# A change to a kernel

A Trainium2 kernel in raw Bass. Each change is traced through the code before it is run; then its result is given, and at the end why.

## The inputs

From the reference program:

~~~python
D_MODEL = 1024
BATCH = 1
SEQ = 256
DEPTH = 2
GRID_W = 64
CTX_LEN = 256
HEAD_DIM = 64
D_CONV = 512
CONV_K = 31
NA_HEADS = 8
NA_MAX_ROWS = 8
NA_COLS = 16
WA_HEADS = 8
WA_KV_HEADS = 2
WA_WINDOW = 128
WA_BLOCK = 128
ROPE_BASE = 10000.0
EPS = 1e-6
D_NA = NA_HEADS * HEAD_DIM
D_WA = WA_HEADS * HEAD_DIM
D_WA_KV = WA_KV_HEADS * HEAD_DIM
SPLIT_SIZES = (2 * D_CONV, D_CONV, D_NA, D_NA, D_NA, D_NA, D_WA, D_WA_KV, D_WA_KV, D_WA, 3 * D_MODEL)
D_IN = sum(SPLIT_SIZES)
SPLIT_POINTS = tuple(int(v) for v in np.cumsum(SPLIT_SIZES)[:-1])
SPLIT_STARTS = (0,) + SPLIT_POINTS
NSA_HEADS = 8
NSA_GROUPS = 2
CMP_BLOCK = 32
CMP_STRIDE = 16
CMP_HIDDEN = 256
SEL_BLOCK = 64
SEL_TOPK = 8
NSA_WINDOW = 512
SWA_HEADS = 8
SWA_GROUPS = 2
SWA_WINDOW = 128
FOX_HEADS = 8
FOX_GATE_BIAS = 3.0
Q_BLOCK = 128
REL_BUCKETS = 32
REL_MAX_DIST = 128
D_FF = 2816
N_BRANCH = 3
LN_EPS = 1e-5
DN_ALPHA = (2 * DEPTH) ** 0.25
DN_BETA = (8 * DEPTH) ** -0.25
W_A = NSA_HEADS * HEAD_DIM
def setup_inputs(seed=0):
    out = dict(first_inputs(seed))
    for name, value in second_inputs(seed + 1).items():
        if name != "x":
            out[name + "_2"] = value
    return out
def setup_inputs(seed=0):
    import zlib
    import numpy as np
    out = dict(_drawn_inputs(seed))
    spreads = {}
    factors = {'ctx': 3.548,
     'norm_g': 8.0,
     'b_ada': 5.718,
     'conv_b': 8.0,
     'cln_g': 8.0,
     'cln_b': 8.0,
     'na_q_norm': 8.0,
     'na_k_norm': 8.0,
     'na_rpb': 8.0,
     'wa_q_norm': 8.0,
     'wa_k_norm': 8.0,
     'wa_sink': 8.0,
     'cmp_pe_k_2': 8.0,
     'cmp_pe_v_2': 7.578,
     'cmp_k_w1_2': 3.358,
     'cmp_k_w2_2': 3.446,
     'swa_sinks_2': 8.0,
     'fox_b_f_2': 64.0,
     'b_gate_2': 64.0}
    for name, (base, spread) in spreads.items():
        noise = np.random.default_rng([zlib.crc32(name.encode()), seed]).standard_normal(out[name].shape)
        drawn = base * np.exp(spread * noise) if base else spread * noise
        out[name] = jnp.asarray(drawn.astype(out[name].dtype))
    for name, factor in factors.items():
        out[name] = (out[name] * factor).astype(out[name].dtype)
    return out
~~~

## The kernel

This version passes the check below. Parts that the changes do not touch are left out, as marked.

~~~python
from contextlib import ExitStack
import numpy as np
import concourse.bass as bass
from concourse import mybir
F32 = mybir.dt.float32
F32R = mybir.dt.float32r
ALU = mybir.AluOpType
ACT = mybir.ActivationFunctionType
AX = mybir.AxisListType
P = 128
D = 1024
KT = D // P
S = 256
# ... lines 14 to 17 left out
CONV_K = 31
PAD = CONV_K // 2
# ... lines 20 to 73 left out
LN_AND_EXP = "natural_log_exp_and_others"
# ... lines 75 to 77 left out
        self.sem, self.n = sem, 0
def build(nc, wstream, xT, ctxT, cT, consts, vecs, rpb, rel, out):
    ctx = ExitStack()
    with ctx:
        names = {}
        def sb(name, shape, dt=F32, stack=ctx, side="left"):
# ... lines 84 to 86 left out
            return stack.enter_context(nc.sbuf_tensor(name, shape, dt, side=side))
# ... lines 88 to 110 left out
        chunk_done = count("chunk_done")
        acc_free = count("acc_free")
        loaded = count("loaded")
        step = count("step")
        read = count("read")
# ... lines 116 to 119 left out
        conv_step = count("conv_step")
# ... lines 121 to 149 left out
        g0 = [0]
# ... lines 151 to 158 left out
        def round_next(act, i, s):
            c = g0[0] + s + 1
            act.wait_ge(landed[c % 2].sem, 16 * (c // 2 + i + 1))
            if c > 1 or not isinstance(i, int) or i:
                act.wait_ge(chunk_done.sem, c - 1 + 2 * i)
# ... lines 164 to 199 left out
        def acc(s, n, at=0):
            a = 2048 * ((g0[0] + s) % 2) + at
            return psum[:, a:a + n]
# ... lines 203 to 212 left out
        def pe_columns(pe, i, s, hi, lo, tok, kt=KT, before=None, out=None, half_read=None):
# ... lines 214 to 228 left out
            mm.then_inc(chunk_done.sem, 1)
        def pe_side_by_side(pe, hi, lo, before, tok=S):
# ... lines 231 to 237 left out
            mm.then_inc(chunk_done.sem, 1)
        def pe_in_parts(pe, j, hi, lo, before, out):
# ... lines 240 to 248 left out
            mm.then_inc(chunk_done.sem, 1)
        def pe_rows(pe, i, s, tok, cols):
# ... lines 251 to 262 left out
            mm.then_inc(chunk_done.sem, 1)
        def pe_stacked(pe, i, s, o, both, first, last):
# ... lines 265 to 271 left out
            mm.then_inc(chunk_done.sem, 1)
# ... lines 273 to 322 left out
        def scales_of(dve, layer, mod, after):
            dve.wait_ge(modulated.sem, after)
            dve.scalar_tensor_tensor(out=scales[:], in0=mod[:, KT:2 * KT, :], scalar=1.0,
                                     in1=par(layer, "norm_g").unsqueeze(2).to_broadcast([P, KT, 2]),
                                     op0=ALU.add, op1=ALU.mult)
        def mod_stage(mod, rows, tables):
            r0, lb, t0, m0 = rooted.n, loaded.n, rows_turned.n, modulated.n
            with nc.Block() as block:
                @block.sync
                def _(sp):
                    sp.wait_ge(read.sem, read.n + 2)
# ... lines 334 to 336 left out
                def _(pe):
                    turn_rows(pe, rows, 2 * KT, 0)
                    pe.matmul(psum[0:2 * HEADS, 2048:2048 + 511], tables[0][:], tables[1][:], start=True, stop=True
                              ).then_inc(read.sem, 1)
                @block.scalar
                def _(act):
                    inverse_root(act, psum[:, 1024:1024 + 2 * S], rs[:], eps_col, r0)
                    act.wait_ge(read.sem, read.n + 1)
                    act.activation(tables[2][:], psum[0:2 * HEADS, 2048:2048 + 511], ACT.Copy).then_inc(read.sem, 1)
                @block.vector
                def _(dve):
                    modulation(dve, mod[:, 0:2 * KT, :], par(0, "b_ada")[:, 0:2 * KT], 0, t0 + 1, m0)
                    for source, by, o in (("wa_sink", -1.0, "wa_minus_sink"), ("sinks", -1.0, "minus_sinks"),
                                          ("b_gate", 0.5, "half_b_gate")):
                        dve.tensor_scalar(vec[:, :, slice(*VECS[o])], vec[:, :, slice(*VECS[source])], by,
                                          None, ALU.mult)
# ... lines 353 to 356 left out
            read.n += 2
            loaded.n += 16
        def ada_stage(rows, scratch, tables):
# ... lines 360 to 363 left out
            with nc.Block() as block:
# ... lines 365 to 381 left out
                def _(pe):
# ... lines 383 to 389 left out
                    for j in range(n):
                        pe_acc(pe, j // 2, j % 2)
                        pe_stacked(pe, j // 2, j % 2, acc(j % 2, 256)[0:4], lambda k: c_both[:, k, :], True, True)
# ... lines 393 to 397 left out
                def _(act):
                    act.preload_act_table_set(LN_AND_EXP)
                    for j in range(n):
                        i, s = j // 2, j % 2
                        round_next(act, i, s)
                        act.wait_ge(chunk_done.sem, g0[0] + s + 1 + 2 * i)
                        act.activation(columns(rows, 2 * i + s, 256), acc(s, 256)[0:4, :], ACT.Copy
# ... lines 405 to 427 left out
        def model_norm(mod, scales, scratch):
# ... lines 429 to 441 left out
            def dve_steps(dve):
                for n in range(KT + 3):
                    if n < KT:
                        dve.tensor_tensor(scratch(n), x[:, n, :], rs[:], ALU.mult).then_inc(scaled_x.sem, 1)
# ... lines 446 to 456 left out
        class Moments:
# ... lines 458 to 488 left out
            def act(self, act, c):
                act.preload_act_table_set(LN_AND_EXP)
                if self.more:
                    act.wait_ge(landed[c % 2].sem, 16 * (c // 2 + 1))
                    act.wait_ge(chunk_done.sem, c - 1)
# ... lines 494 to 507 left out
        def layer_norm(layer, which):
# ... lines 509 to 521 left out
            def dve_steps(dve):
                dve.wait_ge(rooted.sem, r0)
                for n in range(KT + 2):
                    if n < KT:
                        dve.scalar_tensor_tensor(out=src(n), in0=src(n), scalar=gains[:, n:n + 1], in1=rs[:, 0:S],
                                                 op0=ALU.mult, op1=ALU.mult).then_inc(scaled_x.sem, 1)
# ... lines 528 to 550 left out
        class Attention:
# ... lines 552 to 634 left out
            def dve(self, dve, t):
# ... lines 636 to 660 left out
                if t < self.U:
# ... lines 662 to 664 left out
                    if "sink" in u:
                        dve.scalar_tensor_tensor(out=g, in0=m, scalar=-1.0, in1=u["minus_sink"], op0=ALU.mult,
                                                 op1=ALU.min).then_inc(shift.sem, 1)
                    else:
                        dve.tensor_scalar(g, m, u.get("floor", -3e38), -1.0, ALU.max, ALU.mult
                                          ).then_inc(shift.sem, 1)
                if 0 <= v < self.U:
                    n, gate = self.steps[v]["n"], self.steps[v].get("gate")
                    dve.wait_ge(small.sem, self.at(small, v))
                    for half in range(2):
                        p = self.prob[:, v % self.PROBS, half, 0:n]
                        o = dve.tensor_scalar(p, p, self.fac[:, v % 3, half:half + 1], gate and gate[half], ALU.mult,
                                              ALU.mult if gate else ALU.bypass)
# ... lines 678 to 685 left out
                elif v in self.ends:
# ... lines 687 to 726 left out
        def merge_stage(layer, branches, taps_left, y, sg, prod, op_hi, op_lo, tok, take_out, halves):
# ... lines 728 to 760 left out
                                  ).then_inc(lower.sem, 1)
            def chunk(kind, b, i):
                return g0[0] + seq.index((kind, b, i))
# ... lines 764 to 772 stand in the diff
                return 2048 * ((g0[0] + k) % 2)
            def out_of(j, n, at=0):
                a = side(number[j]) + at
                return psum[:, a:a + n]
# ... lines 777 to 790 left out
            def rounds(act, j):
                def half(k, h):
                    c = g0[0] + k
                    if h:
                        act.wait_ge(chunk_done.sem, c - 1)
# ... lines 796 to 802 left out
            with nc.Block() as block:
# ... lines 804 to 815 left out
                def _(pe):
# ... lines 817 to 822 left out
                    for j, (kind, b, i) in enumerate(seq):
                        k = number.get(j)
                        if kind == "ada":
# ... lines 826 to 828 left out
                            continue
# ... lines 830 to 833 left out
                        if k == 4:
                            pe.wait_ge(conv_step.sem, taps_left.c0 + all_taps)
                            sum_tiles(3, lambda k: conv[:, k, 0:tok])
                        elif k == 7:
                            pe.wait_ge(centred.sem, c0 + 4)
                        elif k == 8:
                            sum_tiles(8, lambda k: squares[:, k, :], lambda k: pe.wait_ge(squared.sem, q0 + k + 1))
                        elif k == 12:
# ... lines 842 to 852 left out
                        elif kind == "out":
# ... lines 854 to 876 left out
                def _(act):
# ... lines 878 to 880 left out
                    for j, (kind, b, i) in enumerate(seq):
                        rounds(act, j)
                        k = number.get(j)
                        if kind == "ada":
                            if i == gates:
                                act.wait_ge(rows_turned.sem, t0 + 1)
                            act.wait_ge(chunk_done.sem, g0[0] + j + 1)
# ... lines 888 to 891 left out
                            continue
                        if later and kind == "out":
# ... lines 894 to 896 left out
                            else:
                                act.preload_act_table_set(LN_AND_EXP)
                        if (kind, i) == ("merge", 0):
                            if b:
                                act.wait_ge(chunk_done.sem, chunk("proj", b - 1, 1) + 1)
# ... lines 902 to 908 left out
                        if kind in ("gate", "merge"):
                            act.wait_ge(chunk_done.sem, g0[0] + j + 1)
# ... lines 911 to 918 left out
                        elif kind == "merge":
                            act.activation(sg[:, 2 * (i % 2):2 * (i % 2) + 2, 0:tok],
                                           out_of(j, 2 * tok).rearrange("p (m t) -> p m t", m=2),
                                           ACT.Sigmoid).then_inc(acc_free.sem, 1)
                        elif (kind, b, i) == ("proj", 2, 1):
                            act.wait_ge(chunk_done.sem, g0[0] + j)
                            for part, m in enumerate((slice(0, 4), slice(4, 6), slice(6, 8))):
                                act.wait_ge(added.sem, adds(2, 1 if part else 0, max(part - 1, 0) if part else 1))
                                act.activation(x_hi[:, m, 0:tok], y[:, m, 0:tok], ACT.Copy).then_inc(upper.sem, 1)
                        if k == 5:
                            for k in range(4):
# ... lines 930 to 935 stand in the diff
                            for k in range(4):
                                act.wait_ge(scaled_x.sem, s0 + k + 1)
                                act.activation(conv[:, k, 0:tok], conv[:, k, 0:tok], ACT.Silu, scale=gains[:, k:k + 1],
# ... lines 939 to 947 left out
                def _(dve):
# ... lines 949 to 952 left out
                    inner = 0
                    for j, (kind, b, i) in enumerate(seq):
                        rests(dve, j)
# ... lines 956 to 961 stand in the diff
                                     (mods[1][:], par(1, "b_ada")))[which]
                            modulation(dve, o, of, side(k - 1) + 1024, t0 + which + 1, o0 + 2 * which)
                            if which:
# ... lines 965 to 973 left out
                        if kind == "gate":
# ... lines 975 to 978 left out
                            dve.tensor_tensor(branches[b][:, m, 0:tok], branches[b][:, m, 0:tok], prod[:, m, 0:tok],
                                              ALU.mult).then_inc(mixed.sem, 1)
# ... lines 981 to 987 left out
                        if kind == "proj":
# ... lines 989 to 991 left out
                            dve.wait_ge(chunk_done.sem, g0[0] + j + 1)
                            if b:
                                dve.wait_ge(mixed.sem, m0 + 2 * b + 2)
                            for piece in range(2):
# ... lines 996 to 1000 left out
                                dve.tensor_tensor(prod[:, m, 0:tok] if b else dest, a, sg[:, m, 0:tok], ALU.mult
# ... lines 1002 to 1008 left out
                                else:
                                    dve.wait_ge(parted.sem, parted.n + inner)
                                dve.tensor_tensor(dest, dest, prod[:, m, 0:tok], ALU.add).then_inc(added.sem, 1)
# ... lines 1012 to 1020 stand in the diff
                                                  ).then_inc(centred.sem, 1)
                        elif k == 9:
                            dve.wait_ge(rooted.sem, r0 + 2)
                            for k in range(4):
                                dve.tensor_tensor(conv[:, k, 0:tok], conv[:, k, 0:tok], rs[:, 0:tok], ALU.mult
# ... lines 1026 to 1065 left out
        def block1(layer):
            tok = 2 * S if layer == 0 else S
            sets = tok // S
            with ExitStack() as st:
                conv_out = sb("conv_out", [P, 4, tok], stack=st)
                if layer == 0:
                    at = NA_COLS + 256
                    last_pad = x[:].rearrange("p k t -> p (k t)")[:, at:at + 2 * (S + 2 * PAD)
                                                                  ].rearrange("p (w t) -> p w t", w=2)
                else:
                    last_pad = sb("last_pad", [P, 2, S + 2 * PAD], stack=st, side="right")[:]
                nq = sb("nq", [P, 4, tok], stack=st)
                wq = sb("wq", [P, 4, tok], stack=st)
                with ExitStack() as st5:
# ... lines 1080 to 1092 left out
                    cpad = sb("cpad", [P, 3, 2, S + 2 * PAD], stack=st5, side="right")
# ... lines 1094 to 1097 left out
                    pads = [*(cpad[:, ct] for ct in range(3)), last_pad]
                    conv = Conv(layer, tok, pads, conv_out)
                    with ExitStack() as st3:
                        glu_gate = sb("glu_gate", [P, 4, 2 * S], stack=st3)
                        glu_stage(layer, pads, glu_gate, tok, model_norm(mods[layer], scales, scratch_of_x), na_bias)
                        qkv_stage(layer, tok, conv, nq, nk, nv, wq, wk, wv, glu_gate, st3)
                    attend_both(layer, tok, conv, nq, nk, nv, na_bias, wq, wk, wv)
                with ExitStack() as st2:
# ... lines 1106 to 1111 left out
                    def take_out(dve, j, i, out):
                        dve.wait_ge(chunk_done.sem, g0[0] + j + 1)
                        if layer == 0 and i == 0:
                            dve.wait_ge(stored.sem, stored.n + 32)
                        for m in range(2):
                            for w in range(sets):
                                xs = x[:, 2 * i + m, w * S:w * S + S]
                                dve.scalar_tensor_tensor(
                                    out=xs, in0=out(m, w),
                                    scalar=mods[layer][:, 2 * KT + 2 * i + m, w:w + 1], in1=xs, op0=ALU.mult, op1=ALU.add
                                ).then_inc((acc_free if (m, w) == (1, sets - 1) else parted).sem, 1)
                    merge_stage(layer, (nq, wq, conv_out), conv, y, sg, prod, op_hi, op_lo, tok, take_out,
                                layer == DEPTH - 1)
                    parted.n += OUT_CHUNKS * (2 * sets - 1)
                    stored.n += 0 if layer else 32
        def glu_stage(layer, pads, glu_gate, tok, norm, na_bias):
            sets = tok // S
# ... lines 1129 to 1132 left out
            with nc.Block() as block:
# ... lines 1134 to 1163 left out
                @block.scalar
                def _(act):
                    norm.act(act)
# ... lines 1167 to 1172 stand in the diff
                            wide = acc(j % 2, 1024 if j == 0 else 2 * tok).rearrange("p (m t) -> p m t", m=2)
                            for m in range(2):
                                o = act.activation(pads[2 * j + m][:, 0:sets, PAD:PAD + S],
                                                   wide[:, m, 0:tok].rearrange("p (w t) -> p w t", w=sets), ACT.Copy)
                                o.then_inc((gpart, acc_free)[m].sem, 1)
                        else:
                            act.activation(glu_gate[:, 2 * j - 4:2 * j - 2, 0:tok],
                                           a.rearrange("p (m t) -> p m t", m=2), ACT.Sigmoid
                                           ).then_inc(acc_free.sem, 1)
                @block.gpsimd
                def _(pool):
                    norm.pool(pool)
                    for pad in pads:
                        pool.memset(pad[:, :, 0:PAD], 0.0)
                        pool.memset(pad[:, :, PAD + S:], 0.0)
                @block.vector
                def _(dve):
                    norm.dve(dve)
# ... lines 1191 to 1202 stand in the diff
                                o = na_bias[:, 6 * GRID_W * h:6 * GRID_W * (h + 1)]
                                dve.tensor_tensor(
                                    o.rearrange("p (e c) -> p e c", c=GRID_W),
                                    psum[:, bank[h]:bank[h] + 6 * GRID_W].rearrange("p (e c) -> p e c", c=GRID_W),
                                    const("na_mask").unsqueeze(1).to_broadcast([P, 6, GRID_W]), ALU.add
                                    ).then_inc(hpart.sem, 1)
                        if j == 2:
                            dve.memset(na_bias[:, NA_COLS:], 0.0)
# ... lines 1211 to 1219 stand in the diff
            def __init__(self, layer, tok, pads, out):
                self.tok, self.pads, self.out = tok, pads, out
                self.w, self.b = par(layer, "conv_w"), par(layer, "conv_b")
                self.order = [(ct, k) for k in range(CONV_K) for ct in range(3)] + [(3, k) for k in range(CONV_K)]
                self.here, self.late = self.HERE[layer], len(self.order) - self.LATER[layer]
                self.c0 = conv_step.n
                conv_step.n += len(self.order)
            def taps(self, dve, first, end):
                sets = self.tok // S
                for c in range(first, end):
                    ct, k = self.order[c]
                    src = self.pads[ct][:, 0:sets, k:k + S]
                    o = self.out[:, ct, 0:self.tok].rearrange("p (w t) -> p w t", w=sets)
                    wc = self.w[:, ct * CONV_K + k:ct * CONV_K + k + 1]
                    if k == 0:
                        dve.tensor_scalar(o, src, wc, self.b[:, ct:ct + 1], ALU.mult, ALU.add
                                          ).then_inc(conv_step.sem, 1)
                    else:
                        dve.wait_ge(conv_step.sem, self.c0 + c - (2 if ct < 3 else 0))
                        dve.scalar_tensor_tensor(out=o, in0=src, scalar=wc, in1=o, op0=ALU.mult, op1=ALU.add
                                                 ).then_inc(conv_step.sem, 1)
        def qkv_stage(layer, tok, conv, nq, nk, nv, wq, wk, wv, tmp, st):
            sets = tok // S
# ... lines 1243 to 1245 left out
            plan = [(1, 2 * S, nk[:, 0:2, :]), (1, 2 * S, nk[:, 2:4, :]), (3, 2 * S, wk_once[:]),
# ... lines 1247 to 1249 left out
            tiles = [o.shape[1] for _, _, o in plan]
            KEYS = 2
            wv_features = sb("wv_features", [P, 2 * S], stack=st)
            turned_values = psum[:, 2048 * ((g0[0] + KEYS) % 2) + 1536:2048 * ((g0[0] + KEYS) % 2) + 2048]
            n = QKV_CHUNKS
# ... lines 1255 to 1261 stand in the diff
            b0 = doubled.n
            def spare(e, k):
                a = 2048 * ((g0[0] + e) % 2) + 1024
                return psum[:, a:a + k]
            def squares_of(e):
                return tmp[:, 2 * (e % 2):2 * (e % 2) + tiles[e], 0:plan[e][1]]
            with nc.Block() as block:
# ... lines 1269 to 1279 left out
                def _(pe):
                    def mean_squares(e):
                        t = plan[e][1]
# ... lines 1283 to 1289 left out
                        for m in range(tiles[e]):
# ... lines 1291 to 1293 left out
                    def turn(e):
                        pe.wait_ge(normed.sem, n0 + e + 1)
                        for m in range(tiles[e]):
                            mm = pe.matmul(spare(e, 512)[:, m * S:m * S + S], const("rotate"),
                                           plan[e][2][:, m, 0:S], start=True, stop=True)
                        mm.then_inc(rotated.sem, 1)
                    for j, (gain, t, o) in enumerate(plan):
# ... lines 1301 to 1310 left out
                                                  const("ident"))
                            mm.then_inc(values_turned.sem, 1)
                        if j - 2 in turns:
# ... lines 1314 to 1319 stand in the diff
                        if gain is None:
                            a = acc(j % 2, 1024).rearrange("p (t c) -> p t c", t=4)
                            act.activation(o, a, ACT.Copy).then_inc(acc_free.sem, 1)
                        else:
                            a = acc(j % 2, tiles[j] * t).rearrange("p (m t) -> p m t", m=tiles[j])
# ... lines 1325 to 1331 stand in the diff
                                act.wait_ge(normed.sem, n0 + j - 1)
                            act.activation(squares_of(j), a, ACT.Square).then_inc(acc_free.sem, 1)
                        e = j - 1
                        if 0 <= e < normal:
                            act.wait_ge(step.sem, b + e + 1)
                            t = plan[e][1]
                            inverse_root(act, spare(e, tiles[e] * t).rearrange("p (m t) -> p m t", m=tiles[e]),
# ... lines 1339 to 1344 left out
                def _(dve):
                    first = VECS["na_q"][0]
                    for a in (0, 2):
                        dve.tensor_scalar(gains[:, a:a + 1], vec[:, layer, first + a:first + a + 1], DH ** -0.5,
# ... lines 1349 to 1354 stand in the diff
                            m = turns.index(j - 3)
                            dve.wait_ge(rotated.sem, t0 + m + 1)
                            if m:
                                dve.wait_ge(finished.sem, c0 + m)
                            k = tiles[j - 3]
                            dve.tensor_tensor(sines[:, 0:k], spare(j - 3, k * S).rearrange("p (m t) -> p m t", m=k),
                                              const("sin").unsqueeze(1).to_broadcast([P, k, S]), ALU.mult
                                              ).then_inc(sined.sem, 1)
                        conv.taps(dve, cuts[j], cuts[j + 1])
                @block.gpsimd
                def _(pool):
                    def norm(e):
                        pool.wait_ge(gpart.sem, w0 + e + 1)
                        pool.wait_ge(rooted.sem, r0 + 2 * e + 2)
                        o = plan[e][2]
                        pool.tensor_tensor(o, o, squares_of(e), ALU.mult).then_inc(normed.sem, 1)
                    def cosine(e):
                        pool.wait_ge(rotated.sem, t0 + turns.index(e) + 1)
                        q = plan[e][2][:, :, 0:S]
                        pool.tensor_tensor(q, q, const("cos").unsqueeze(1).to_broadcast([P, tiles[e], S]), ALU.mult
                                           ).then_inc(cosined.sem, 1)
                    def finish(e):
# ... lines 1377 to 1379 left out
                        q = plan[e][2][:, :, 0:S]
                        pool.tensor_tensor(q, q, sines[:, 0:tiles[e]], ALU.add).then_inc(finished.sem, 1)
# ... lines 1382 to 1394 left out
            step.n += normal
            rooted.n += 2 * normal
            gpart.n += normal
# ... lines 1398 to 1404 stand in the diff
            used(n)
        def before_zeros(t, at, zeros):
            return bass.AP(t.tensor, t.offset + at, [list(t.ap[0]), [zeros - at, 2], [1, 256]])
# ... lines 1408 to 1422 left out
        def attend_both(layer, tok, conv, nq, nk, nv, na_bias, wq, wk, wv):
            with ExitStack() as st:
# ... lines 1425 to 1432 left out
                with nc.Block() as block:
# ... lines 1434 to 1438 left out
                    def _(dve):
                        cuts = [conv.here + (conv.late - conv.here) * t // a.U for t in range(a.U + 1)]
                        for t in range(a.length):
                            a.dve(dve, t)
                            if t < a.U:
                                conv.taps(dve, cuts[t], cuts[t + 1])
# ... lines 1445 to 1489 left out
        def ffn_stage(layer, norm, more=True, bias=None):
# ... lines 1491 to 1495 left out
            d0, v0 = tile_done.n, updated.n
            r0, h0, l0, x0 = read.n, upper.n, lower.n, affine.n
            with ExitStack() as st:
# ... lines 1499 to 1513 left out
                with nc.Block() as block:
# ... lines 1515 to 1520 left out
                    def _(pe):
# ... lines 1522 to 1530 left out
                        def last_chunk(i, s):
# ... lines 1532 to 1534 left out
                            for m in order:
# ... lines 1536 to 1540 left out
                                mm.then_inc((chunk_done if m == order[-1] else tile_done).sem, 1)
                        def chunk(i, s, start):
# ... lines 1543 to 1556 left out
                            mm.then_inc(chunk_done.sem, 1)
# ... lines 1558 to 1566 left out
                    def _(act):
                        if norm:
                            norm.act(act)
                        def chunk(i, s):
                            if not (norm and first(i, s)):
                                round_next(act, i, s)
                            act.wait_ge(chunk_done.sem, g0[0] + s + 1 + 2 * i)
                            act.wait_ge(acc_free.sem, g0[0] + s - 1 + 2 * i)
                            act.activation(gate[:, s, :], acc(s, S), ACT.Silu).then_inc(read.sem, 1)
# ... lines 1576 to 1583 left out
                    def _(dve):
                        if norm:
                            norm.dve(dve)
                        def chunk(i, s):
                            if not (norm and first(i, s)):
                                rest_next(dve, i, s)
                            dve.wait_ge(read.sem, r0 + s + 1 + 2 * i)
                            dve.wait_ge(lower.sem, l0 + s - 1 + 2 * i)
                            up_at = 512 if norm and first(i, s) else S
                            dve.scalar_tensor_tensor(out=hid[:, s, :], in0=acc(s, S, up_at), scalar=0.5,
                                                     in1=gate[:, s, :], op0=ALU.mult, op1=ALU.mult
# ... lines 1595 to 1600 left out
                        for n, m in enumerate(order):
                            if n < KT - 1:
                                dve.wait_ge(tile_done.sem, d0 + n + 1)
                            else:
                                dve.wait_ge(chunk_done.sem, g0[0] + up + down)
                            o = dve.scalar_tensor_tensor(out=x[:, m, 0:S], in0=x[:, m, 0:S], scalar=DN_ALPHA,
                                                         in1=psum[:, 512 * m:512 * m + S], op0=ALU.mult, op1=ALU.add)
# ... lines 1608 to 1627 left out
            read.n += up
# ... lines 1629 to 1685 left out
        def pe_half_columns(pe, j, half, hi, lo, kt, place, middle, before=None):
# ... lines 1687 to 1698 left out
        def pe_half_rows(pe, j, t, cols, middle):
# ... lines 1700 to 1702 left out
            o = acc(j, cols, t * 256)
# ... lines 1704 to 1725 left out
        def act_woven(act, a, items, extra, half_chunk):
            pending = None
            for what, j, half in items:
# ... lines 1729 to 1734 left out
                elif what == "extra":
# ... lines 1736 to 1745 left out
        def round_ahead(act, j, half):
            c = g0[0] + j + 1
            if half == 0:
                act.wait_ge(landed[c % 2].sem, 16 * (c // 2 + 1))
                act.wait_ge(chunk_done.sem, c - 1)
            round_half(act, c, 0, half)
        def attend_and_project(a, forget, plan):
            n = len(plan)
            u0, c0, d0 = upper.n, copied.n, doubled.n
            halves = [j for j, (kind, _, _) in enumerate(plan) if kind in ("kk", "kd")]
# ... lines 1756 to 1759 left out
            def result(j):
                return acc(j, 512).rearrange("p (m t) -> p m t", m=2)
            with nc.Block() as block:
                @block.sync
                def _(sp):
                    for j in range(n):
                        load_one(sp, j // 2, j % 2)
                        if j == KEYS + 2:
# ... lines 1768 to 1770 left out
                            for part in plan[KEYS][1]:
# ... lines 1772 to 1774 left out
                    sp.wait_ge(doubled.sem, d0 + 64)
                @block.tensor
                def _(pe):
                    hi, lo = model_operand(S)
                    split = SplitSteps(pe, a)
                    for what, j, half in items:
                        if what == "step":
                            split.step(j)
                        elif what == "extra":
                            forget.pe(pe, j)
                        elif (j, half) != (KEYS, 1):
                            kind, o, _ = plan[j]
                            if kind == "r":
                                mm = pe_half_rows(pe, j, half, o.shape[2], split.rest)
                            else:
                                mm = pe_half_columns(pe, j, half, hi, lo, KT, lambda m: acc(j, S, S * m), split.rest)
                            if half or j == KEYS:
                                mm.then_inc(chunk_done.sem, 1)
                @block.scalar
                def _(act):
                    def take(j):
                        kind, o, scale = plan[j]
                        act.wait_ge(chunk_done.sem, g0[0] + j + 1)
# ... lines 1798 to 1800 left out
                        elif kind == "kd":
                            for g, (r, done) in enumerate(((low, copied), (high, upper))):
                                act.activation(o[0][r, g, :], acc(j, S)[r], ACT.Copy).then_inc(done.sem, 1)
# ... lines 1804 to 1812 left out
                def _(dve):
                    def take(j):
                        kind, o, scale = plan[j]
                        if kind == "kk":
                            dve.wait_ge(upper.sem, u0 + halves.index(j) + 1)
                            dve.scalar_tensor_tensor(out=o[1], in0=result(j), scalar=scale, in1=o[0].bitcast(F32),
                                                     op0=ALU.mult, op1=ALU.subtract).then_inc(acc_free.sem, 1)
                        elif kind == "kd":
                            dve.wait_ge(upper.sem, u0 + halves.index(j) + 1)
                            dve.wait_ge(copied.sem, c0 + 1)
                            for g, (r, done) in enumerate(((low, copied), (high, acc_free))):
                                dve.tensor_tensor(o[1][r, g, :], acc(j, S)[r], o[0][r, g, :].bitcast(F32),
                                                  ALU.subtract).then_inc(done.sem, 1)
                    for what, j, half in items:
                        if what == "step":
                            a.dve(dve, j)
                        elif what == "extra":
# ... lines 1830 to 1840 left out
        def attend_and_merge(a, branches, y, sg, prod, bias, moments):
# ... lines 1842 to 1853 left out
            def projected(j, piece):
                return psum[:, 512:1024] if piece else acc(j, 512)
            def adds(b, h, piece):
                return a0 + 4 * (b - 1) + 2 * h + piece + 1
            with nc.Block() as block:
# ... lines 1859 to 1862 left out
                def _(pe):
                    hi, lo = model_operand(S)
                    split = SplitSteps(pe, a)
                    for what, j, half in items:
                        if what == "step":
                            split.step(j)
                            continue
# ... lines 1870 to 1891 left out
                        if half:
                            mm.then_inc(chunk_done.sem, 1)
# ... lines 1894 to 1897 left out
                def _(act):
                    def y_upper(m):
                        act.activation(x_hi[:, m, 0:S], y[:, m, :], ACT.Copy, scale=0.5).then_inc(upper.sem, 1)
                    def take(j):
                        kind, b, i = seq[j]
                        if kind == "merge":
                            act.wait_ge(chunk_done.sem, g0[0] + j + 1)
# ... lines 1905 to 1915 left out
                    def half_chunk(j, half):
# ... lines 1917 to 1919 left out
                        if (j, half) == (last_proj, 1):
                            act.wait_ge(chunk_done.sem, g0[0] + j)
# ... lines 1922 to 1926 left out
                def _(dve):
# ... lines 1928 to 1932 left out
                    def take(j):
                        kind, b, i = seq[j]
                        if kind == "out":
                            xs = x[:, 2 * i:2 * i + 2, 0:S]
                            dve.wait_ge(chunk_done.sem, g0[0] + j + 1)
                            dve.scalar_tensor_tensor(out=xs, in0=xs, scalar=DN_ALPHA,
                                                     in1=acc(j, 2048 if i == 0 else 2 * S).rearrange(
                                                         "p (m t) -> p m t", m=2)[:, :, 0:S],
                                                     op0=ALU.mult, op1=ALU.add).then_inc(acc_free.sem, 1)
# ... lines 1942 to 1947 left out
                        dve.wait_ge(chunk_done.sem, g0[0] + j + 1)
                        for piece in range(2):
# ... lines 1950 to 1953 left out
                            dve.scalar_tensor_tensor(
                                out=prod[:, m, :] if b else dest, in0=sg[:, m, :], scalar=1.0,
                                in1=projected(j, piece).rearrange("p (m t) -> p m t", m=2), op0=ALU.add,
                                op1=ALU.mult).then_inc((parted, acc_free)[piece].sem, 1)
# ... lines 1958 to 1979 left out
                    for m in range(2):
                        xs = x[:, KT - 2 + m, 0:S]
                        dve.wait_ge(*((tile_done.sem, tile_done.n + 1), (chunk_done.sem, g0[0] + n))[m])
                        dve.scalar_tensor_tensor(out=xs, in0=xs, scalar=DN_ALPHA, in1=acc(n - 1, S, 512 * m),
                                                 op0=ALU.mult, op1=ALU.add).then_inc((updated, acc_free)[m].sem, 1)
# ... lines 1985 to 1996 left out
        def project_and_compress(layer, plan, norm, kkc, vc, v_b, gates, st):
# ... lines 1998 to 2007 left out
            c0, d0, s0 = copied.n, doubled.n, stored.n
# ... lines 2009 to 2014 left out
            with nc.Block() as block:
# ... lines 2016 to 2069 left out
                def _(act):
                    norm.act(act)
                    for j, (kind, o, scale) in enumerate(plan):
                        if j:
                            round_next(act, j // 2, j % 2)
                        act.wait_ge(chunk_done.sem, g0[0] + j + 1)
# ... lines 2076 to 2086 left out
                        if j == 4:
                            act.wait_ge(read.sem, rb + 16)
# ... lines 2089 to 2093 left out
                    for j in range(m):
# ... lines 2095 to 2098 left out
                        if j % 2:
                            act.wait_ge(chunk_done.sem, g0[0] + n + j + 1)
# ... lines 2101 to 2109 left out
                def _(dve):
                    def flatten(which):
                        dve.wait_ge(doubled.sem, d0 + 32)
                        for w in which:
                            pe_ = par(layer, "pe_k" if w < 2 else "pe_v")
                            for a in range(2):
                                r = slice(a * DH, a * DH + DH)
                                for half in range(2):
# ... lines 2118 to 2120 left out
                                    dve.tensor_tensor(flat[r, w, tp, :], src,
                                                      pe_[r, tp].unsqueeze(2).to_broadcast([DH, 8, NC_CMP]), ALU.add
                                                      ).then_inc(read.sem, 1)
# ... lines 2124 to 2134 left out
                    for j in range(n + m):
                        if j:
                            rest_next(dve, j // 2, j % 2)
                        if j in halves:
                            _, o, scale = plan[j]
                            dve.wait_ge(upper.sem, u0 + halves.index(j) + 1)
                            if plan[j][0] == "kk":
                                dve.scalar_tensor_tensor(out=o[1], in0=result(j), scalar=scale, in1=o[0].bitcast(F32),
                                                         op0=ALU.mult, op1=ALU.subtract).then_inc(acc_free.sem, 1)
# ... lines 2144 to 2167 left out
        class Forget:
# ... lines 2169 to 2180 left out
            def dve(self, dve, part):
# ... lines 2182 to 2200 left out
                if part > 4 and part % 2:
                    for h in range(part - 5, part - 3):
                        dve.wait_ge(read.sem, self.rb + part - 3)
# ... lines 2204 to 2217 left out
            def pe(self, pe, part):
# ... lines 2219 to 2228 left out
                if part >= 4 and part % 2 == 0:
# ... lines 2230 to 2233 left out
                    for h in range(part - 4, part - 2):
# ... lines 2235 to 2238 left out
                        mm.then_inc(read.sem, 1)
# ... lines 2240 to 2287 left out
        with nc.Block() as block:
            @block.vector
            def _(dve):
                dve.wait_ge(rooted.sem, rooted.n)
                for k in range(KT):
                    dve.scalar_tensor_tensor(out=x[:, k, 0:S], in0=x[:, k, 0:S], scalar=gains[:, k:k + 1],
                                             in1=rs[:, 0:S], op0=ALU.mult, op1=ALU.mult).then_inc(scaled_x.sem, 1)
# ... lines 2295 to 2459 left out
def kernel(**inputs):
# ... lines 2461 to 2463 left out
    def tiles(a):
# ... lines 2465 to 2481 left out
~~~

## The check

Each version is built for the chip and then run in the instruction-level simulator with its race detector on. The run must end, and the outputs must be finite and agree with the reference within bounds. A version can fail by a data race, a semaphore race, a deadlock, NaN or inf, wrong values, a read of memory that it has not written, or a refusal by the build. The simulator fills memory that was never written with NaN and refuses most reads of bytes that still belong to an earlier tile.

## Change 1, to the kernel above

~~~diff
--- before.py
+++ after.py
@@ -764,9 +764,10 @@
             def adds(b, h, piece):
                 return a0 + 4 * (b - 1) + 2 * h + piece + 1
             conv, squares = branches[2], prod[:, :, 0:tok]
-            beside = 4
+            beside = {0: 12, 1: 12, 3: 7}
             all_taps = len(taps_left.order)
-            cuts = [taps_left.late + (all_taps - taps_left.late) * k // beside for k in range(beside + 1)]
+            cuts = {k: [taps_left.late + (all_taps - taps_left.late) * sum(beside[e] for e in beside if e < end) // 31
+                        for end in (k, k + 1)] for k in beside}
             gains, biases = par(layer, "cln_g"), par(layer, "cln_b")
             b0, c0, q0, r0, s0, f0 = step.n, centred.n, squared.n, rooted.n, scaled_x.n, affine.n
             def side(k):
@@ -930,6 +931,7 @@
                                 act.wait_ge(centred.sem, c0 + k + 1)
                                 act.activation(squares[:, k, :], conv[:, k, 0:tok], ACT.Square).then_inc(squared.sem, 1)
                         elif k == 8:
+                            act.preload_act_table_set(LN_AND_EXP)
                             act.wait_ge(step.sem, b0 + 2)
                             inverse_root(act, sums(8), rs[:, 0:tok], eps_col, r0)
                         elif k == 10:
@@ -956,6 +958,8 @@
                         if kind == "ada":
                             continue
                         k = number[j]
+                        if k in beside:
+                            taps_left.taps(dve, *cuts[k])
                         if later and k - 1 in turns:
                             chunks, which = turns[k - 1]
                             o, of = ((mods[0][:, 2 * KT:, :], par(0, "b_ada")[:, 2 * KT:]),
@@ -1012,9 +1016,7 @@
                             if (b, i) == (2, 1):
                                 y_lower(1, slice(4, 6))
                                 y_lower(2, slice(6, 8))
-                        if k < beside:
-                            taps_left.taps(dve, cuts[k], cuts[k + 1])
-                        elif k == beside:
+                        if k == 4:
                             dve.wait_ge(step.sem, b0 + 1)
                             for k in range(4):
                                 dve.tensor_tensor(conv[:, k, 0:tok], conv[:, k, 0:tok], sums(3), ALU.subtract
@@ -1167,6 +1169,8 @@
                     for j in range(n):
                         if j:
                             round_next(act, j // 2, j % 2)
+                        if j == n - 1:
+                            continue
                         act.wait_ge(chunk_done.sem, g0[0] + j + 1)
                         a = acc(j % 2, 2 * tok)
                         if j < 2:
@@ -1191,12 +1195,9 @@
                     for j in range(n):
                         if j:
                             rest_next(dve, j // 2, j % 2)
-                        if j >= 2:
+                        if j == 2:
                             dve.wait_ge(acc_free.sem, g0[0] + j + 1)
-                            for m in (2 * j - 4, 2 * j - 3):
-                                v = pads[m][:, 0:sets, PAD:PAD + S]
-                                dve.tensor_tensor(v, v, glu_gate[:, m, 0:tok].rearrange("p (w t) -> p w t", w=sets),
-                                                  ALU.mult).then_inc(read.sem, 1)
+                            gate_pads(dve, pads, glu_gate, (0, 1), tok)
                         if j in (1, 2):
                             dve.wait_ge(parted.sem, f0 + j)
                             for h in range(4 * j - 4, 4 * j):
@@ -1211,9 +1212,15 @@
             loaded.n += 32
             parted.n += 2
             hpart.n += HEADS
-            read.n += 4
+            read.n += 2
             gpart.n += 2
             used(n)
+        def gate_pads(dve, pads, glu_gate, tiles, tok):
+            sets = tok // S
+            for m in tiles:
+                v = pads[m][:, 0:sets, PAD:PAD + S]
+                dve.tensor_tensor(v, v, glu_gate[:, m, 0:tok].rearrange("p (w t) -> p w t", w=sets), ALU.mult
+                                  ).then_inc(read.sem, 1)
         class Conv:
             HERE = (84, 82)
             LATER = (CONV_K, 16)
@@ -1255,7 +1262,7 @@
             normal = 7
             turns = (2, 3, 4)
             here = conv.here
-            share = [0] + [t // S for _, t, _ in plan]
+            share = [0] + [t // S * weight for (_, t, _), weight in zip(plan, (1.5, 1.5, 1, 1, 1, 1, 1, 1, 0))]
             cuts = [round(here * sum(share[:j + 1]) / sum(share)) for j in range(n + 1)]
             b, r0, w0, n0, t0, s0, f0, c0, d0 = (c.n for c in (
                 step, rooted, gpart, normed, rotated, sined, cosined, finished, read))
@@ -1314,6 +1321,10 @@
                             turn(j - 2)
                 @block.scalar
                 def _(act):
+                    act.wait_ge(chunk_done.sem, g0[0])
+                    act.activation(tmp[:, 2:4, 0:tok], acc(-1, 2 * tok).rearrange("p (m t) -> p m t", m=2), ACT.Sigmoid
+                                   ).then_inc(acc_free.sem, 1)
+                    act.preload_act_table_set(LN_AND_EXP)
                     for j, (gain, t, o) in enumerate(plan):
                         round_next(act, j // 2, j % 2)
                         act.wait_ge(chunk_done.sem, g0[0] + j + 1)
@@ -1325,7 +1336,7 @@
                             if j == KEYS:
                                 act.activation(wv_features[:], acc(j % 2, 2 * S, 2 * S), ACT.Copy
                                                ).then_inc(values_taken.sem, 1)
-                            act.wait_ge(read.sem, d0 + 4)
+                            act.wait_ge(read.sem, d0 + 6)
                             act.activation(o, a, ACT.Identity, scale=gains[:, gain:gain + 1]
                                            ).then_inc(gpart.sem, 1)
                             if j >= 2:
@@ -1349,6 +1360,9 @@
                                           None, ALU.mult).then_inc(read.sem, 1)
                         dve.tensor_copy(gains[:, a + 1:a + 2], vec[:, layer, first + a + 1:first + a + 2]
                                         ).then_inc(read.sem, 1)
+                    dve.wait_ge(acc_free.sem, g0[0])
+                    gate_pads(dve, conv.pads, tmp, (2, 3), tok)
+                    dve.wait_ge(read.sem, d0 + 6)
                     for j in range(n):
                         rest_next(dve, j // 2, j % 2)
                         if j - 3 in turns:
@@ -1398,7 +1412,7 @@
             normed.n += normal
             for c in (rotated, sined, cosined, finished):
                 c.n += len(turns)
-            read.n += 4
+            read.n += 6
             for c in (values_taken, values_turned, values_placed):
                 c.n += 1
             doubled.n += 64
~~~

### Trace

1. The diff, in order.
 - `merge_stage`: `beside` becomes `{0: 12, 1: 12, 3: 7}` and `cuts` a dict of tap ranges (`conv_step`, `conv_out`, the pads).
 - ACT, `k == 8`: `preload_act_table_set(LN_AND_EXP)` is added.
 - DVE: taps move to the head of trips k = 0, 1, 3. The centring branch becomes `if k == 4`.
 - `glu_stage` ACT: the last chunk is rounded for, but its Sigmoid is skipped (`acc_free`, `glu_gate[:, 2:4]`).
 - `glu_stage` DVE: only tiles 0 and 1 are gated; `read.n += 2`; new helper `gate_pads`.
 - `qkv_stage`: weighted `share`; ACT first runs the postponed Sigmoid from `acc(-1, 2 * tok)` into `tmp[:, 2:4]`; the threshold becomes `d0 + 6`; DVE gates pads 2 and 3; `read.n += 6`.

2. Tap ranges in the merge. `LATER = (CONV_K, 16)` leaves 31 taps in layer 0. Prefix sums are 0, 12, 24 (for end 2 and 3), 31. `31 * s // 31` gives 0-12, 12-24 and 24-31, so the ranges join from `late` = 93 to 124. Layer 1 leaves 16: 16*12//31 = 6, 16*24//31 = 12, 16*31//31 = 16, so 0-6, 6-12, 12-16 over 108 to 124. Each tap is issued once and in order. `conv_step` reaches `c0 + 124`, which PE awaits at `k == 4`.

3. Can the moved taps deadlock? A tap waits only for `conv_step`, which DVE itself increments. For ct = 3 the wait is `c0 + c`, all earlier taps. Layer 0's tap 93 is k = 0 of tile 3 and waits for nothing. The last range is issued at trip k = 3, before DVE waits at k = 4 for `step.sem, b0 + 1`. The cycle stays open.

4. Does moving taps ahead of the trip's body drop an ordering that PE used? PE at k == 4 waits for the full `conv_step`, then runs `sum_tiles(3, ...)`. Formerly that count also placed the body of DVE trip 3 before it; now it covers only trips up to 2. The candidate in trip 3 is a modulation reading `side(2) + 1024`, or a body for k = 3. `sum_tiles(3)` is read back as `sums(3)`; if that lies on side 3, it is the opposite half of PSUM from side 2. A modulation of trip 2 (side 1, same half as side 3) still precedes the taps of trip 3 in DVE's strict FIFO, and the count rises at completion. What remains is chunk 4 itself, which shares a half with chunk 2. Whether `turns` contains 2, and whether PE waits for `modulated` there, stands in lines left out. This is an open risk and not a shown fault.

5. Centring chain. `if k == 4:` followed by `elif k == 9` keeps the branch structure, and `k` is still the chunk number there. The inner `for k in range(4)` shadows it only after the test, as before. `if k in beside` stands after the `ada` continue, where `k = number[j]` is set.

6. Preload at ACT k == 8. It precedes `inverse_root`, whose table set it names. Silu comes at k == 10, a different branch, and the Trainium skill ("ScalarE: Activation LUTs") says that a compiler pass puts a load before activations that need one. The preload touches no tensor or count.

7. `glu_stage` with four chunks (1024 gated columns, 256 each). ACT at j = 0 and 1 writes pads 0-1 and 2-3; j = 2 writes `glu_gate[:, 0:2]`; j = 3 only runs `round_next`, so the first qkv chunk is still rounded. `acc_free` ends at old g0 + 3, that is new g0 - 1. DVE at j == 2 waits for `g0[0] + 3`, met by ACT's third in-order increment, and gates pads 0 and 1 with `glu_gate` tiles 0 and 1. No printed DVE line still wants the fourth increment. `rest_next` runs for j = 3 as before.

8. Postponed Sigmoid: are the bytes right? Chunk 3 went to `acc(1)` with old g0, half (g0_old + 1) % 2. In qkv, `acc(-1)` is half (g0_old + 4 - 1) % 2, the same. Width `2 * tok` is 1024 fp32 in layer 0 (two banks) and 512 in layer 1 (one), the old width. The target `tmp` is the `glu_gate` passed in by `block1`, tiles 2:4 and columns 0:tok, exactly what `2 * j - 4:2 * j - 2` named at j = 3. The wait `chunk_done >= g0[0]` covers PE's last matmul.

9. Could PE overwrite or collide with those banks? Chunk 0 of qkv lies on the other half. So do `spare(0, ...)` and `turned_values` (`KEYS` = 2, even offset). Chunk 1 takes the half being read. The accumulator wait is in an unprinted `pe_acc`; the sibling formula printed in the ffn, `g0[0] + s - 1 + 2 * i`, would give g0 at j = 1, which is exactly the Sigmoid's increment. At j = 0 it would give g0 - 1, already reached at the end of glu. Thus the missing increment blocks nobody before ACT issues it, and it guards the right half.

10. `acc_free` on DVE: `dve.wait_ge(acc_free.sem, g0[0])`. Before it the value is g0 - 1, and the next increment is the Sigmoid's, on ACT's FIFO ahead of chunk 0's. No other increment of it is printed in qkv before then, so no different increment can meet this wait first.

11. `read` count. Gains: two iterations of two ops, 4. `gate_pads` over (2, 3): 2 more. So d0 + 6 is reached. Glu adds 2, qkv 6, total 8, equal to the old 4 + 4, and `d0` is taken after glu's `read.n += 2`. All these increments are by DVE in order. ACT's Sigmoid stands before ACT's wait for `d0 + 6`, and DVE's gating needs only the Sigmoid, so there is no cycle.

12. Is `tmp[:, 2:4]` reused too early? `squares_of(0)` writes tiles 0-1 and `squares_of(1)` tiles 2-3. Each ACT Square follows `act.wait_ge(read.sem, d0 + 6)`, by when DVE has finished reading tiles 2 and 3. Tiles 0 and 1 were read in glu, and their two increments are included in `d0`. Closed for both halves.

13. Pads before taps. DVE has no free same-engine read-after-write (the Trainium skill, "VectorE: DVE Perf Modes"). The new `dve.wait_ge(read.sem, d0 + 6)` stands between the gating and `conv.taps`, and covers glu's two gates as well. Pads 2 and 3 were filled by ACT and edged by pool in glu's block. `gate_pads` touches only PAD:PAD+S, in place, which the Vector engine may do in SBUF. Layer 0's pad 3 lies in `x` and already had to live through qkv, since its taps start at 93, later than `HERE` = 84.

14. `share`: nine weights; the q, k and v columns of both branches sum to 2304, nine chunks of 256, so `zip` drops nothing. Sums are multiples of 0.5, hence `here * s / s` is exactly 84 or 82, and `round` yields ints. The last share is 0, giving an empty final range with `cuts[9] == here`. Attention resumes at `conv.here`.

15. Weighing. Counts balance, the tap ranges tile exactly, and no deadlock or stale read appears. The riskiest new access is the read of `acc(-1)` inside qkv, closed by the Sigmoid's `.then_inc(acc_free.sem, 1)` under the accumulator rule, and on DVE's side by the `g0[0]` wait. The residue is step 4's weaker meaning of the full `conv_step`, which would surface as a data race only if unprinted lines relied on it. The forecast is a pass.

Verdict before the run: it passes the check (chance of passing: 80 in 100).

### Result

The version passed the check. It also gave the right result on a Trainium2 chip.

## Why change 1 passed

A near version failed with a data race:

~~~text
RaceCondition: Single-core race (core 0)
READ(cpad) without proper synchronization with prior op WRITE(cpad) which is DVE instruction #68, but this READ is only synchronized with DVE instructions through #63.
Prior Instruction I-1631 : DVE TensorTensor wait:S[acc_free]>=12 out=[dt.float32@cpad_set+1159:[[1716, 128], [286, 2], [1, 256]]] in=[dt.float32@cpad_set+1159:[[1716, 128], [286, 2], [1, 256]], dt.float32@glu_gate_set+1024:[[2048, 128], [1, 512]]] op=AluOpType.mult  update:S[read]++1
[cut]
~~~

From that version to this one:

~~~diff
--- before.py
+++ after.py
@@ -1213,5 +1213,5 @@
             parted.n += 2
             hpart.n += HEADS
-            read.n += 4
+            read.n += 2
             gpart.n += 2
             used(n)
@@ -1337,5 +1337,5 @@
                                 act.activation(wv_features[:], acc(j % 2, 2 * S, 2 * S), ACT.Copy
                                                ).then_inc(values_taken.sem, 1)
-                            act.wait_ge(read.sem, d0 + 4)
+                            act.wait_ge(read.sem, d0 + 6)
                             act.activation(o, a, ACT.Identity, scale=gains[:, gain:gain + 1]
                                            ).then_inc(gpart.sem, 1)
@@ -1363,4 +1363,5 @@
                     dve.wait_ge(acc_free.sem, g0[0])
                     gate_pads(dve, conv.pads, tmp, (2, 3), tok)
+                    dve.wait_ge(read.sem, d0 + 6)
                     for j in range(n):
                         rest_next(dve, j // 2, j % 2)
@@ -1412,5 +1413,5 @@
             for c in (rotated, sined, cosined, finished):
                 c.n += len(turns)
-            read.n += 4
+            read.n += 6
             for c in (values_taken, values_turned, values_placed):
                 c.n += 1
~~~

The change breaks most easily where `gate_pads(dve, conv.pads, tmp, (2, 3), tok)` moves into `qkv_stage`, ahead of `conv.taps` on the same engine. A tap with `k == 0` waits for nothing, and its source is the gated pad. The line that keeps this right is `dve.wait_ge(read.sem, d0 + 6)` before the loop: four gain writes plus two gates.

The near version lacks that line. Its message names the unordered write: offset 1159 is 2*572 + 15, tile 2 of `cpad` at `PAD`, multiplied by `glu_gate` at 1024, tile 2. The wait `acc_free>=12` is `g0[0]`. The reader is not named; likely it is tap (2, 0) on DVE.

The other three hunks only renumber: booking 4 in glu, where 2 are made, put `d0` two too high, so its `d0 + 4` was the same absolute value as the present `d0 + 6`.

Before the change the gating stood in the glu block and the taps in the next; likely the block boundary ordered them.

The deciding rule is that DVE program order does not order a read after a write. The message shows the checker's form, and the DVE Perf Modes page asks for the semaphore. That page also says one intervening DVE op removed the measured staleness, and before tap (2, 0) at least three stand here (the gate of pad 3 and the taps (0, 0) and (1, 0)), so harm to the near version on a chip is unclear (not run).

The trace in hindsight. Step 13 decided it: it names the read-after-write and the wait that orders gating before the taps. Step 15 ranked the read of `acc(-1)` as riskiest, while the near run failed on the pad. Recounted: tap ranges 0-12, 12-24, 24-31 and 0-6, 6-12, 12-16; `read` 2 + 6 = 8; both sides of `acc(-1)` agree. Step 9 rested on the unprinted `pe_acc`, and step 4 on the unprinted contents of `turns`. The simulator pass settles both doubts for the checker, and the chip gave the right result.

To carry over. When a producer on the Vector engine is moved into the same block as its Vector consumer, check for a semaphore wait between them that counts the moved writes, above all where the first consumer has no wait of its own.
